# A change to a kernel

A Trainium2 kernel in raw Bass. Each change is traced through the code before it is run; then its result is given, and at the end why.

## The inputs

From the reference program:

~~~python
D_MODEL = 1024
BATCH = 1
SEQ = 256
DEPTH = 2
CHUNK = 64
N_A_LAYERS = DEPTH // 2
N_B_LAYERS = DEPTH - N_A_LAYERS
MIX_WIDTH = D_MODEL
MEM_TOKENS = 256
MEM_HEADS = 4
MEM_WIDTH = D_MODEL // 4
MEM_HEAD_DIM = MEM_WIDTH // MEM_HEADS
A_WIDTH = MIX_WIDTH - MEM_WIDTH
A_HEADS = 4
A_HEAD_DIM = A_WIDTH // A_HEADS
A_CONV = 4
B_HEAD_DIM = 64
B_HEADS = A_WIDTH // B_HEAD_DIM
B_WIDTH = B_HEADS * B_HEAD_DIM
BAND_CHUNKS = 9
BAND = BAND_CHUNKS * CHUNK
KV_PAD = BAND - CHUNK
MAX_REL = 128
REL_SIZE = MAX_REL + CHUNK
D_FF = ((8 * D_MODEL // 3 + 127) // 128) * 128
FFN_CONV = 3
A_IN = 4 * A_WIDTH + 2 * A_HEADS + MEM_WIDTH
B_IN = B_WIDTH + MEM_WIDTH
EPS = 1e-6
GRID_W = 64
CTX_LEN = 256
NA_HEADS = 8
NA_HEAD_DIM = 64
NA_WIDTH = NA_HEADS * NA_HEAD_DIM
NA_KH = 8
NA_KW = 16
HG_HEADS = 4
HG_KEY_DIM = 128
HG_VAL_DIM = 128
HG_KEY = HG_HEADS * HG_KEY_DIM
HG_VAL = HG_HEADS * HG_VAL_DIM
HG_CHUNK = 32
D_FF_2 = 2816
CONV_W = 3
N_EVEN = (DEPTH + 1) // 2
N_ODD = DEPTH // 2
def setup_inputs(seed=0):
    out = dict(first_inputs(seed))
    for name, value in second_inputs(seed + 1).items():
        if name != "x":
            out[name + "_2"] = value
    return out
def setup_inputs(seed=0):
    import zlib
    import numpy as np
    out = dict(_drawn_inputs(seed))
    spreads = {}
    factors = {'a_conv_b': 6.293,
     'ffn_conv_b': 3.687,
     'norm_mix_w_2': 4.556,
     'norm_ffn_w_2': 5.873,
     'na_rpb_2': 8.0,
     'hg_lb_logits_2': 8.0,
     'hg_norm_w_2': 8.0,
     'od_conv_b_2': 64.0,
     'ffn_conv_b_2': 8.0,
     'final_norm_w_2': 8.228}
    for name, (base, spread) in spreads.items():
        noise = np.random.default_rng([zlib.crc32(name.encode()), seed]).standard_normal(out[name].shape)
        drawn = base * np.exp(spread * noise) if base else spread * noise
        out[name] = __import__('jax').numpy.asarray(drawn.astype(out[name].dtype))
    for name, factor in factors.items():
        out[name] = (out[name] * factor).astype(out[name].dtype)
    return out
~~~

## The kernel

This version passes the check below. Parts that the changes do not touch are left out, as marked.

~~~python
import concourse.bass as bass
from concourse import mybir
from contextlib import ExitStack
FP = mybir.dt.float32
FR = mybir.dt.float32r
U32 = mybir.dt.uint32
ACT = mybir.ActivationFunctionType
ALU = mybir.AluOpType
AXX = mybir.AxisListType.X
P = 128
D = 1024
KB = D // P
T = 256
# ... lines 14 to 62 left out
        self.unit, self.kind, self.half, self.src = unit, kind, half, src
        self.number, self.banked, self.filled = number, banked, filled
def plan():
    jobs, unit, number, banked, last, ada, seen, split = {}, 0, 0, 0, [], {}, 0, [0]
# ... lines 67 to 79 left out
        jobs[name] = out
        unit += units
    return jobs, unit, last, ada, split
JOBS, NU, LAST, ADA, SPLIT = plan()
# ... lines 84 to 95 left out
def ahead(v):
    return v + 2 + FILLS.get(v + 2, 0)
# ... lines 98 to 134 left out
def build(nc, io, out):
    JN = JOBS
    with ExitStack() as ctx:
# ... lines 138 to 161 left out
        rs = sb("rs", [P, T])
# ... lines 163 to 190 left out
        ctx_t = [idle(1536, T), idle(1792, T)]
# ... lines 192 to 194 left out
        sq = area(arena_floats - KB * T, KB, T)
# ... lines 196 to 220 left out
        f_y = area(8704, 2, T)
# ... lines 222 to 237 left out
        gain_sq = area(2048, KB, P)
# ... lines 239 to 274 left out
        Dn = [psum(f"D{i}") for i in range(4)]
# ... lines 276 to 315 left out
        def ffn_bank(i, r, f):
            if f == 3 and isinstance(i, int) and i == 0:
                return (L[0], L[1], Dn[2], Dn[3])[r]
            return FB[i if isinstance(i, int) and i < 2 else 2][r]
        NARROW = ([Dn[0], Dn[1]], [Dn[2][:, 0:T], Dn[2][:, T:512]], [N0[:, 0:T], Dn[3][:, 0:T]])
        WIDE = ([Dn[0], Dn[1], M0], [Dn[2][:], Dn[3][:]], [N0[:, 0:T]])
        ld = {n: sem(f"ld_{n}") for n in ("x", "vec", "con", "gate", "ctx", "band", "nbias", "hcons", "finw", "crow")}
# ... lines 323 to 325 left out
        raw_used = [sem(f"raw_used{i}") for i in range(RING)]
        unit_hi = sem("unit_hi")
        job_done, job_evac = sem("job_done"), sem("job_evac")
        out_done = sem("out_done")
# ... lines 330 to 336 stand in the diff
            "at_sc", "at_max", "at_exp", "at_nrm", "at_tp", "at_pt", "at_o", "hgf_sig", "hgq_silu",
            "c_row_ready", "xt_turned", "xt_copied", "gate_turned", "gate_copied", "od_half", "od_low", "fin_sq", "fin_rv", "fin_rs", "lb_in", "lb_exp", "hg_fg", "hg_g", "hg_b", "hg_bd", "hg_e", "hg_kd", "hg_att", "hg_kdt",
            "hg_am", "hg_u", "hg_st", "hg_o", "hg_sq", "hg_rv", "hg_rs", "hg_sc", "hg_tr", "hg_h", "od_h")}
# ... lines 340 to 346 left out
        def evacuated(name):
            j = JOBS[name][0]
            return j.banked
# ... lines 350 to 353 left out
        def finished(name):
            return JOBS[name][-1].number + 1
        block = ctx.enter_context(nc.Block())
        @block.sync
        def _(sp):
# ... lines 359 to 367 left out
            sp.dma_start(gw[:], io["gate"]).then_inc(ld["gate"], 16)
# ... lines 369 to 385 left out
        def _(gp):
            def add_squares(stat_number):
                two, done = sq[:, 0:2, :], GP_SIX.index(stat_number)
                for i in (1, 2):
                    gp.wait_ge(R["sq_done"], 4 * stat_number + i + 1)
                    if i == 2:
                        gp.wait_ge(R["sq_pair"], 2 * done + 1)
                    nc.gpsimd.tensor_tensor(two, two, sq[:, 2 * i:2 * i + 2, :], ALU.add).then_inc(R["sq_pair"], 1)
                gp.wait_ge(R["sq_pair"], 2 * done + 2)
                nc.gpsimd.tensor_tensor(sq[:, 0, :], sq[:, 0, :], sq[:, 1, :], ALU.add).then_inc(R["sq_six"], 1)
# ... lines 396 to 415 left out
            nc.gpsimd.tensor_tensor(gain_sq, fin_g, fin_g, ALU.mult).then_inc(R["gain_sq"], 1)
            gp.wait_ge(R["gain_sq"], 1)
            nc.gpsimd.tensor_scalar(gain_sq, gain_sq, EPS, 1.0 / D, ALU.add, ALU.mult).then_inc(R["gain_sq"], 1)
            gp.wait_ge(R["h_lo_done"], KB * 7)
# ... lines 420 to 423 left out
            gp.wait_ge(R["mix_lo_done"], MIX["od"])
            gp.dma_start(final_rows, io["finw"]).then_inc(ld["finw"], 16)
            add_squares(7)
# ... lines 427 to 433 stand in the diff
                    act.wait_ge(job_done, prior_job(v))
                A.activation(whi[weight_slot(v)][:], raw[v % RING][:], ACT.Copy).then_inc(unit_hi, 1)
            def rows_out():
                name, j = MODS[copied[0]]
                if copied[0] % 4 == 3:
                    act.wait_ge(*used(j.unit))
                    if copied[0] > 3:
                        act.wait_ge(R["ada_turned"], copied[0] // 4)
                    A.activation(ada_row[:], m_rows, ACT.Copy).then_inc(R["ada_out"], 1)
                copied[0] += 1
            def upto(v):
                while made[0] <= min(v, NU - 1):
                    if made[0] not in ADA_UNITS:
                        hi(made[0])
                    made[0] += 1
            def jobs(name, after=None):
                for n, j in enumerate(JOBS[name]):
                    upto(ahead(j.unit))
                    if after:
                        if LAST[j.unit] == j.number + 1:
                            upto(ahead(j.unit) + 1)
                        act.wait_ge(job_evac, j.banked + 1)
                        after(n, j)
# ... lines 457 to 462 stand in the diff
                A.activation(dst, var[:], ACT.Sqrt).then_inc(R["rs_done"], 1)
            def stat(src, ready):
                for i in range(4):
                    act.wait_ge(*ready(i))
                    square(src, i)
                root()
            def apply(shift=None, col=0, before=None):
                base = KB * applied[0]
                applied[0] += 1
                if before:
                    act.wait_ge(job_done, before)
                for k in range(KB):
                    act.wait_ge(R["t_done"], base + k + 1)
                    dst = h_hi[:, k, col:col + T]
                    if shift is None:
                        A.activation(dst, t[:, k, :], ACT.Copy).then_inc(R["h_hi_done"], 1)
                    else:
                        A.activation(dst, t[:, k, :], ACT.Identity, bias=shift(k)).then_inc(R["h_hi_done"], 1)
            def ffn_parts(n):
                return lambda i: (R["x_ready"], 4 * n + i + 1)
            def rows_hi(g, i, col=0):
                for c in (2 * i, 2 * i + 1):
                    A.activation(h_hi[:, c, col:col + T], x[:, c, :], ACT.Identity, scale=g(c)) \
                        .then_inc(R["h_hi_done"], 1)
            def attention(tl, t0, g0, banks, beside={}, after={}, extra={}):
                pairs = len(tl) // 2
                SB_, PT_, OB = banks
                for s in range(pairs + 3):
# ... lines 491 to 501 left out
                    for i in (2 * s, 2 * s + 1):
# ... lines 503 to 512 left out
                        if kind == 1 and j in after:
                            act.wait_ge(job_evac, j.banked + 1)
# ... lines 515 to 537 left out
            def ffn(name, f, func, token_rows=False, each_block=None):
# ... lines 539 to 541 left out
                def wh(r, b, turn):
                    v = unit(2 + b, r)
                    act.wait_ge(raw_full[v % RING], turn * (16 * each) + 16 * (v // RING + 1))
                    act.wait_ge(job_done, turn * (3 * TURN) + (j0 + 3 * (2 + b) + r - SLOTS + 1))
                    A.activation(whi[(w0 + r) % SLOTS][:], raw[v % RING][:], ACT.Copy).then_inc(unit_hi, 1)
                def low(i, r, number):
                    if r % 2 == 0:
                        act.wait_ge(R["ffn_half"], i * 2 + (2 * NI * f + r // 2 + 1))
                    else:
                        act.wait_ge(job_done, number + 1)
# ... lines 552 to 565 left out
                def gate(i):
                    act.wait_ge(R["ffn_y"], i + (f * NI + 1))
                    A.activation(f_s, f_y, func).then_inc(R["ffn_act"], 1)
                def hidden(i, down, to=hd_hi[:]):
                    act.wait_ge(R["ffn_h"], i + (f * NI + 1))
                    if down is not None:
                        act.wait_ge(job_done, down)
# ... lines 573 to 653 left out
            def q_silu(n, j):
                dst = (aq if n < 3 else ak)[:, 2 * (n % 3):2 * (n % 3) + 2, :]
                A.activation(dst, m_y[n % 2], ACT.Silu).then_inc(R["q_silu"], 1)
            def o_sig(n, j):
                dst = ao[:, 2 * n:2 * n + 2, :]
                A.activation(dst, dst, ACT.Sigmoid).then_inc(R["o_sig"], 1)
# ... lines 660 to 682 left out
            def output_gate(n):
                j = JOBS["a_o"][n]
                act.wait_ge(job_evac, j.banked + 1)
# ... lines 686 to 688 left out
            for h in range(MH + 1):
# ... lines 690 to 697 left out
                if h:
# ... lines 699 to 702 left out
                    A.activation(m_sq[:, 0, :], Dn[2][:, 0:T], ACT.Square).then_inc(R["ml_sq"], 1)
# ... lines 704 to 722 left out
            for i in range(4):
                b2 = slice(2 * i, 2 * i + 2)
                A.activation(ctx_sq[:, b2, :], t[:, b2, :], ACT.Square).then_inc(R["cx_sq"], 1)
# ... lines 726 to 729 left out
            def a_rows(n, j):
                square(x, n)
                rows_hi(lambda k: vc("ffn_g", k), n)
            jobs("a_out", a_rows)
            upto(JOBS["ffn0"][2].unit)
# ... lines 735 to 742 stand in the diff
            upto(JOBS["kv_v0"][0].unit)
            root()
            act.wait_ge(R["cx_rv"], 1)
            A.activation(rs2, rs2, ACT.Sqrt).then_inc(R["cx_rs"], 1)
# ... lines 747 to 750 left out
            def ctx_hi(k, b):
                act.wait_ge(R["ctx_t"], k + 1)
                shift = mod[:].rearrange("p a b c -> p (a b c)")[:, bass.ds(2 * k + 1, 1)]
                A.activation(h_all[:, bass.ds(k, 1), 2 * T:3 * T], ctx_t[b % 2].unsqueeze(1), ACT.Identity, bias=shift) \
                    .then_inc(R["h_hi_done"], 1)
            attention(T_B, len(T_A), 2, NARROW, BESIDE_B)
            upto(JOBS["b_out"][2].unit)
            def b_rows(n, j):
                square(x, n)
                rows_hi(lambda k: vc("ffn_g", KB + k), n)
                upto(JOBS["b_out"][3].unit)
            jobs("b_out", b_rows)
            upto(JOBS["ffn1"][2].unit)
            root()
# ... lines 765 to 772 stand in the diff
            apply(lambda k: mod[:, 0, k, 0:1])
            upto(JOBS["e_hq0"][0].unit)
            def f_sig(d, h):
                A.activation(hf[d][:, h, :], hf[d][:, h, :], ACT.Sigmoid).then_inc(R["hgf_sig"], 1)
            def silu(a):
                A.activation(a, a, ACT.Silu).then_inc(R["hgq_silu"], 1)
            def of(name, half=0):
                act.wait_ge(job_evac, JOBS[name][half].banked + 1)
            jobs("e_ff0", lambda n, j: f_sig(0, n if j.half == 0 else 1))
            act.wait_ge(R["v1_done"], 1)
            A.activation(rs2, v1, ACT.Sqrt, scale=EPS).then_inc(R["rs1_done"], 1)
            jobs("e_fb0", lambda n, j: f_sig(1, n if j.half == 0 else 1))
            rows_out()
            jobs("e_hq0", lambda n, j: silu(hq[:, 0:2, :]))
            def turned_keys(e):
                act.wait_ge(R["hg_att"], e + 1)
                A.activation(s_kt.rearrange("p a b -> p (a b)"), Dn[1][:], ACT.Copy).then_inc(R["hg_kdt"], 1)
# ... lines 790 to 849 left out
                    h = e // 2 - 2
                    act.wait_ge(R["hg_h"], h + 1)
                    A.activation(mix_hi[:, 4 + h, :], hf[0][:, h, T:512], ACT.Copy).then_inc(R["mix_hi_done"], 1)
# ... lines 853 to 859 stand in the diff
            for _ in range(4):
# ... lines 861 to 868 stand in the diff
            def od_rests(j):
                n = WIDE_BANK[j.number]
                for c, b in enumerate(wide_banks(j)):
                    if c == 0:
                        act.wait_ge(R["od_half"], n + 1)
                    else:
                        act.wait_ge(job_done, j.number + 1)
                    if c == 0 and n > 1:
                        act.wait_ge(job_evac, j.banked - 1)
                    A.activation(od_low[n % 2][:, c, :], b[:, 0:T], ACT.Copy).then_inc(R["od_low"], 1)
            for n, j in enumerate(JOBS["o_b"]):
                upto(ahead(j.unit))
# ... lines 881 to 888 left out
            for n, j in enumerate(JOBS["o_cu"]):
                upto(j.unit + 2)
                od_rests(j)
                if n and n % 2 == 0:
# ... lines 893 to 899 stand in the diff
                rows_out()
            ffn("ffn3", 3, ACT.Gelu, token_rows=True)
            def row_square(n):
                act.wait_ge(R["x_ready"], 4 * 3 + n + 1)
                A.activation(xt_sq[n], xt[:, n // 2, 512 * (n % 2):512 * (n % 2) + 512], ACT.Square, scale=1.0 / 32.0,
# ... lines 905 to 916 left out
        def _(dve):
            V = nc.vector
            steps, made, stats, applied, rounded = [0], [0], [0], [0], [0]
            def step(ins):
                ins.then_inc(dve_step, 1)
                steps[0] = steps[0] + 1
            def sync():
                dve.wait_ge(dve_step, steps[0])
# ... lines 925 to 929 left out
            def upto(v):
                while made[0] <= min(v, NU - 1):
                    if made[0] not in ADA_UNITS:
                        lo(made[0])
# ... lines 934 to 943 stand in the diff
                        after[n]()
            def both(dst, j):
                n = WIDE_BANK[j.number]
                for c, b in enumerate(wide_banks(j)):
                    dve.wait_ge(R["od_low"], 2 * n + c + 1)
                    ins = V.tensor_tensor(dst[:, c, :], b[:, T:512], od_low[n % 2][:, c, :], ALU.add)
# ... lines 950 to 954 left out
            def stat(dim=D):
                dve.wait_ge(R["ss_done"], stats[0] + 1)
                stats[0] += 1
# ... lines 958 to 960 left out
            def fold(blocks, at, last=False):
                dst = sq[:, 0:blocks, :]
                add = V.tensor_tensor(dst, dst, sq[:, at:at + blocks, :], ALU.add)
                if last:
                    add.then_inc(R["sq_fold"], 1)
# ... lines 966 to 968 left out
            def apply(g, src=None, dst=None, shift=None, col=0, before=None, to_h=True):
                src = x if src is None else src
                dst = t if dst is None else dst
                dve.wait_ge(R["rs_done"], stats[0])
                if before:
                    dve.wait_ge(job_done, before)
# ... lines 975 to 977 left out
                if to_h:
                    for q in range(KB):
                        dve.wait_ge(R["h_hi_done"], rounded[0] + q + 1)
                        a, b = h_lo[:, q, col // T, :], h_hi[:, q, col:col + T].bitcast(FP)
                        if shift is None:
                            V.tensor_tensor(a, t[:, q, :], b, ALU.subtract).then_inc(R["h_lo_done"], 1)
                        else:
                            V.scalar_tensor_tensor(a, t[:, q, :], shift(q), b, ALU.add, ALU.subtract) \
                                .then_inc(R["h_lo_done"], 1)
# ... lines 987 to 989 left out
            def rows_lo(g, i, col=0):
                for c in (2 * i, 2 * i + 1):
                    dve.wait_ge(R["h_hi_done"], rounded[0] + c + 1)
                    V.scalar_tensor_tensor(h_lo[:, c, col // T, :], x[:, c, :], g(c), h_hi[:, c, col:col + T].bitcast(FP),
                                           ALU.mult, ALU.subtract).then_inc(R["h_lo_done"], 1)
                if i == 3:
                    rounded[0] += KB
# ... lines 997 to 1011 left out
            def attention(tl, t0, g0, mixbase, banks, beside={}, evac=None, after={}):
# ... lines 1013 to 1015 left out
                for s in range(pairs + 2):
# ... lines 1017 to 1046 left out
                    for i, kind, j in fillers:
                        if kind == 1:
                            dve.wait_ge(job_done, j.number + 1)
                            evac[j](bank(j)).then_inc(job_evac, 1)
                        if i in after:
                            after[i]()
# ... lines 1053 to 1058 left out
            def residual(name, gate=None, g=None):
                def rows(n):
                    upto(JOBS[name][-1].unit)
                    dve.wait_ge(job_evac, JOBS[name][n].banked + 1)
                    rows_lo(g, n)
                def evac(n, j, b):
                    if gate is None:
# ... lines 1066 to 1071 stand in the diff
                    rows(n - 1)
                    if name == "b_out" and n > 1:
                        dve.wait_ge(R["sq_done"], 4 * stats[0] + n)
# ... lines 1075 to 1081 stand in the diff
                unit, each = ffn_unit(name)
                d0 = SPLIT[JOBS[name][0].unit]
                at = VECS["ffn_conv"][0] + 8 * NI * f
                def wl(r, b, turn):
# ... lines 1086 to 1091 left out
                def columns(b, turn, half):
                    v = column_unit(b)
                    if not half:
# ... lines 1095 to 1114 left out
                def whole(i, r, dst):
                    dve.wait_ge(R["ffn_low"], i * 4 + (4 * NI * f + r + 1))
                    V.tensor_tensor(dst, ffn_bank(i, r, f)[:, T:512], f_a[:, r % 2, :], ALU.add).then_inc(R["ffn_free"], 1)
                def convolve(i, b=None, turn=None):
                    for c in range(2):
# ... lines 1120 to 1123 left out
                        if tapped:
                            if not scaled:
                                V.tensor_tensor(g_, g_, rs[:], ALU.mult).then_inc(R["ffn_g"], 1)
# ... lines 1127 to 1159 left out
                if not scaled:
                    stat()
                    dve.wait_ge(R["rs_done"], stats[0])
# ... lines 1163 to 1207 left out
                if rows is not None:
                    upto(unit(i, 4))
                    return rows(finished(name))
                for n in range(4):
# ... lines 1212 to 1218 stand in the diff
                        step(V.tensor_tensor(part, pair(Dn[n][:]), over_rows(rs[:]), ALU.mult))
                        sync()
                        V.tensor_tensor(dst, dst, part, ALU.add).then_inc(R["x_ready"], 1)
                        if f == 0 and n == 0:
                            upto(unit(i, 4))
                        if g is not None and n:
                            dve.wait_ge(R["x_ready"], 4 * f + n)
                            rows_lo(g, n - 1)
                    else:
                        for c in range(2):
                            dst = x[:, 2 * n + c, :]
                            ins = V.scalar_tensor_tensor(dst, Dn[n][:, c * T:c * T + T], gate(2 * n + c), dst,
                                                         ALU.mult, ALU.add)
                            if c:
                                ins.then_inc(R["x_ready"], 1)
# ... lines 1234 to 1236 left out
                if g is not None:
                    dve.wait_ge(R["x_ready"], 4 * f + 4)
# ... lines 1239 to 1261 left out
            def qk_conv(n, j, b):
                if n >= 2:
                    dve.wait_ge(R["q_silu"], n - 1)
# ... lines 1265 to 1310 left out
            def store_av(n):
                def run(b):
                    if n % 2 == 0:
                        half = P if n == 0 else 0
# ... lines 1315 to 1322 left out
            def output_gate(n):
                j = JOBS["a_o"][n]
                dve.wait_ge(job_done, j.number + 1)
                V.tensor_copy(ao[:, 2 * n:2 * n + 2, :], pair(bank(j)[:])).then_inc(job_evac, 1)
# ... lines 1327 to 1338 left out
            def numerator(h):
                full, half, pr = pieces(h)
# ... lines 1341 to 1351 left out
                dve.wait_ge(R["o_sig"], min(h + 1, 3))
# ... lines 1353 to 1379 left out
            for h in range(MH):
                full, half, pr = pieces(h)
# ... lines 1382 to 1403 left out
                V.tensor_copy(mod_mark[:], ones[:, 0:1]).then_inc(R["mod_ready"], 1)
# ... lines 1405 to 1414 left out
                V.tensor_tensor(rs2, rs2, arena[:, bass.ds(k * T + 3584, T)], ALU.add).then_inc(R["cx_fold"], 1)
# ... lines 1416 to 1527 left out
            def decays(e):
                d = e % 2
                dve.wait_ge(R["hg_g"], e + 1)
                order = (lambda ap: ap[:, ::-1]) if d else (lambda ap: ap)
# ... lines 1532 to 1639 left out
            def noise_columns():
# ... lines 1641 to 1644 left out
                V.tensor_copy(mod_mark[:], ones[:, 0:1]).then_inc(R["mod_ready"], 1)
                dve.wait_ge(R["mod_ready"], 3)
# ... lines 1647 to 1666 left out
            for n, j in enumerate(JOBS["o_b"]):
                upto(ahead(j.unit))
                dve.wait_ge(job_done, j.number + 1)
                dst = ogb[:, 2 * n:2 * n + 2, :]
                if n == 0:
                    V.tensor_copy(dst, pair(bank(j)[:])).then_inc(job_evac, 1)
                else:
                    both(dst, j).then_inc(job_evac, 1)
# ... lines 1675 to 1678 left out
            def short_conv(n):
                dve.wait_ge(job_evac, JOBS["o_cu"][2 * n + 1].banked + 1)
# ... lines 1681 to 1693 left out
            for n, j in enumerate(JOBS["o_cu"]):
                upto(j.unit + 2)
                dve.wait_ge(job_done, j.number + 1)
                c_or_u(n, j, bank(j)).then_inc(job_evac, 1)
                dve.wait_ge(job_evac, j.banked + 1)
# ... lines 1699 to 1706 left out
            def row_update(n, done):
# ... lines 1708 to 1710 left out
                else:
                    dve.wait_ge(job_done, done)
                step(V.tensor_tensor(y_part[n % 2], Dn[n][:], gate_wide[:, c], ALU.mult))
                sync()
                V.tensor_tensor(xt[:, n // 2, c], xt[:, n // 2, c], y_part[n % 2], ALU.add).then_inc(R["x_ready"], 1)
# ... lines 1716 to 1739 left out
        def _(pe):
            mm = nc.tensor.matmul
            stats, h_in = [0], [0]
            def mm3(dst, w, h, start, stop):
                for n, (a, b) in enumerate(((0, 0), (0, 1), (1, 0))):
                    ins = mm(dst, w[a], h[b], start=start and n == 0, stop=stop and n == 2, skip_group_check=True)
                return ins
            def row_cols(src, k, c, n):
                if src == "mix":
# ... lines 1749 to 1755 stand in the diff
                if 0 in parts and begin:
                    if ready is None:
                        pe.wait_ge(*used(j.unit))
                    if j.banked >= 2:
                        pe.wait_ge(job_evac, j.banked - 1)
                b = L[j.banked % 2]
                halves = (0,) if j.kind == "fm2" else parts
                def product(part, k, start, stop, terms=((0, 0), (0, 1), (1, 0))):
                    if j.kind in ("fm", "ffn"):
                        dst = b[:, part * T:part * T + T]
                        W = [q[:, k, part * P:part * P + P] for q in w]
                        H = row_cols(j.src, k, c0, cw)
                    elif j.kind == "fm2":
                        dst = b[:]
                        W = [q[:, k, j.half * P:j.half * P + P] for q in w]
                        H = row_cols(j.src, k, 0, 512)
                    else:
                        dst = b[:, part * 256:part * 256 + 256]
                        at = (c0 if j.kind == "tm" else j.half * T) + part * P
                        W = row_cols(j.src, k, at, P)
                        H = [q[:, k, :] for q in w]
                    for n, (wn, hn) in enumerate(terms):
                        ins = mm(dst, W[wn], H[hn], start=start and n == 0, stop=stop and n == len(terms) - 1,
                                 skip_group_check=True)
                    return ins
                if first and h_base is not None and mid is None:
                    assert j.kind == "fm"
                    for rounded, terms in (("h_hi_done", ((0, 0), (1, 0))), ("h_lo_done", ((0, 1),))):
                        for n, k in enumerate(order):
                            pe.wait_ge(R[rounded], h_base + k + 1)
                            for part in halves:
                                ins = product(part, k, rounded == "h_hi_done" and n == 0 and part == 0,
                                              rounded == "h_lo_done" and n == len(order) - 1, terms)
                elif first:
                    for n, k in enumerate(order):
                        if h_base is not None:
                            pe.wait_ge(R["h_lo_done"], h_base + k + 1)
                        if mixed is not None:
                            pe.wait_ge(R["mix_lo_done"], mixed(k))
                        if ready is not None:
                            ready(k)
                        for part in halves:
                            ins = product(part, k, begin and n == 0 and part == 0, end and n == len(order) - 1)
                        if mid and n % 2:
                            mid(n // 2)
                else:
# ... lines 1802 to 1814 stand in the diff
                        after[n]()
            def turn(n):
                pe.wait_ge(R["ada_out"], n + 1)
                for c in range(2):
# ... lines 1819 to 1831 left out
            def sums(i):
                pe.wait_ge(R["sq_done"], 4 * stats[0] + i + 1)
# ... lines 1834 to 1841 left out
            def last_sums():
# ... lines 1843 to 1846 left out
                if stats[0] == 3:
                    pe.wait_ge(R["sq_fold"], 1)
                else:
                    pe.wait_ge(R["sq_six"], GP_SIX.index(stats[0]) + 1)
                mm(N0[:, 0:T], ones[:, 0:P], sq[:, 0, :], start=True, stop=False)
                pe.wait_ge(R["sq_done"], 4 * stats[0] + 4)
# ... lines 1853 to 1866 left out
            def attention(tl, t0, g0, mixbase, banks, beside={}, after={}, mixed=None, lead=False):
# ... lines 1868 to 1871 left out
                for s in range(pairs + 2):
                    if s < pairs:
                        for i in (2 * s, 2 * s + 1):
# ... lines 1875 to 1877 left out
                            if a["needs"]:
                                pe.wait_ge(job_evac, stored(a["needs"]))
# ... lines 1880 to 1913 left out
            def boundary_sums(i):
                if i == 0:
                    pe.wait_ge(R["gain_sq"], 2)
                pe.wait_ge(R["sq_done"], 4 * stats[0] + i + 1)
# ... lines 1918 to 1928 left out
            def gate_turns(n):
                pe.wait_ge(R["mod_ready"], 5)
# ... lines 1931 to 1936 left out
            def ffn(name, f, mid=None, behind=sums, token_rows=False, then=None, behind_loop=None):
# ... lines 1938 to 1943 left out
                def rest(w, bank, part):
# ... lines 1945 to 1947 left out
                    ins.then_inc(job_done if part else R["ffn_half"], 1)
                def weights(slot):
                    return [q[slot][:].rearrange("p (k n) -> p k n", n=256) for q in (whi, wlo)]
                def first_chunk():
                    pe.wait_ge(*used(jl[0].unit))
                    if f == 3:
                        pe.wait_ge(job_evac, jl[0].filled)
                    w = weights(w0)
                    if f < 2:
                        for k in range(KB):
                            pe.wait_ge(R["h_lo_done"], h_in[0] + k + 1)
# ... lines 1959 to 1966 left out
                    for k in range(KB):
                        pe.wait_ge(R["h_hi_done"], h_in[0] + k + 1)
# ... lines 1969 to 1972 left out
                    for k in range(KB):
                        pe.wait_ge(R["h_lo_done"], h_in[0] + k + 1)
                        for part in range(2):
                            ins = mm(ffn_bank(0, part, f)[:, 0:T], w[0][:, k, part * P:part * P + P], h_all[:, k, 0:T],
                                     start=False, stop=k == KB - 1, skip_group_check=True)
                            if k == KB - 1:
                                ins.then_inc(job_done if part else R["ffn_half"], 1)
                    h_in[0] += KB
                def chunk(unit_used, slot, i, which):
                    pe.wait_ge(*unit_used)
                    w = weights(slot)
                    for part in range(2):
                        r = 2 * which + part
                        if isinstance(i, int) and i == 1 and part == 0 and which == 0:
                            pe.wait_ge(R["rv_done"], stats[0])
# ... lines 1988 to 1997 left out
                def down(unit_used, slot, i, first=False):
# ... lines 1999 to 2001 left out
                    if token_rows:
# ... lines 2003 to 2007 left out
                        ins.then_inc(job_done, 1)
# ... lines 2009 to 2015 left out
                    ins.then_inc(job_done, 1)
                def last_down():
# ... lines 2018 to 2022 left out
                    if token_rows:
                        for n in range(4):
                            at, c = (n // 2) * P, 512 * (n % 2)
                            for kt in range(2):
                                ins = mm3(Dn[n][:], [q[:, kt, at:at + P] for q in (mix_hi, mix_lo)],
                                          [q[:, kt, c:c + 512] for q in w], False, kt == 1)
                            ins.then_inc(R["down_done"] if n < 3 else job_done, 1)
                        return
                    for c in range(KB):
                        for kt in range(2):
                            ins = mm3(Dn[c // 2][:, (c % 2) * T:(c % 2) * T + T],
                                      [q[:, kt, c * P:c * P + P] for q in w],
# ... lines 2035 to 2040 stand in the diff
                first_chunk()
                if then:
                    then()
                if token_rows:
                    pe.wait_ge(R["xt_copied"], 4)
                pe.wait_ge(job_evac, jl[0].filled)
# ... lines 2047 to 2083 left out
            def gate_products():
                pe.wait_ge(ld["gate"], 16)
# ... lines 2086 to 2107 left out
            def scores(h):
                full, half, pr = pieces(h)
# ... lines 2110 to 2122 left out
            pe.wait_ge(R["q_silu"], 6)
# ... lines 2124 to 2128 left out
            for h in range(MH):
                full, half, pr = pieces(h)
# ... lines 2131 to 2137 left out
                weighted(Dn[3][:, 0:T], lambda s: v_one[:, s, h * P:h * P + P]).then_inc(R["ml_num"], 1)
# ... lines 2139 to 2157 left out
            def ctx_sums():
                pe.wait_ge(R["cx_fold"], KB + 1)
                mm(m_rows, ones[:, 0:P], rs2, start=True, stop=True).then_inc(R["cx_ss"], 1)
# ... lines 2161 to 2163 left out
            pe.wait_ge(R["rs_done"], stats[0])
            for tb in range(2):
                ins = mm(Dn[2][:, tb:tb + 1], rs[0:1, tb * P:tb * P + P], ones[0:1, 0:1], start=True, stop=True)
            ins.then_inc(R["rs_turn"], 1)
# ... lines 2168 to 2173 left out
            def split_entry(ja, jb):
# ... lines 2175 to 2182 left out
                pe.wait_ge(job_evac, jb.banked - 1)
                pe.wait_ge(R["h_lo_done"], h_in[0])
# ... lines 2185 to 2188 left out
                for k in range(KB):
                    pe.wait_ge(R["h_hi_done"], h_in[0] + k + 1)
# ... lines 2191 to 2344 left out
    by_name.update(b_q2=np.stack([bw[2], bo[0], bo[1]]))
# ... lines 2346 to 2426 left out
~~~

## The check

Each version is built for the chip and then run in the instruction-level simulator with its race detector on. The run must end, and the outputs must be finite and agree with the reference within bounds. A version can fail by a data race, a semaphore race, a deadlock, NaN or inf, wrong values, a read of memory that it has not written, or a refusal by the build. The simulator fills memory that was never written with NaN and refuses most reads of bytes that still belong to an earlier tile.

## Change 1, to the kernel above

~~~diff
--- before.py
+++ after.py
@@ -330,7 +330,7 @@
         dve_step, act_step = sem("dve_step"), sem("act_step")
         R = {n: sem(n) for n in (
             "ones_set", "sc_clear", "pick_clear", "ml_fold", "cc_ready", "rows_clear", "ada_out", "ada_turned", "ctx_hi", "ctx_lo", "piece_hi", "piece_lo", "sq_done", "sq_pair", "sq_six", "ss_done", "rv_done", "rs_done", "t_done",
-            "h_hi_done", "h_lo_done", "rs_turn", "ctx_t", "gain_sq", "cx_sq", "cx_fold", "cx_ss", "cx_rv", "cx_rs", "sq_fold", "x_ss", "v1_done", "rs1_done", "x_ready", "mod_ready", "q_silu", "o_sig",
+            "h_hi_done", "h_lo_done", "rs_turn", "ctx_t", "gain_sq", "cx_sq", "cx_fold", "cx_ss", "cx_rv", "cx_rs", "sq_fold", "x_ss", "v1_done", "rs1_done", "x_ready", "x_six", "down_six", "res_half", "mod_ready", "q_silu", "o_sig",
             "gate_parts", "gate_copy", "gate_T", "gate_in", "gate_e", "gate_l", "row_ready", "em_exp", "em_ready",
             "acol_T", "acol_ready", "ml_s", "ml_arg", "ml_e", "ml_mask", "ml_p", "ml_num", "ml_sq", "ml_ss",
             "ml_post", "ml_rv", "ml_rs", "ml_h", "mix_hi_done", "mix_lo_done", "ffn_half", "ffn_low", "ffn_free", "ffn_y", "ffn_g", "ffn_tap", "ffn_h", "ffn_act", "hdh_done", "hdl_done", "down_done",
@@ -427,7 +427,7 @@
         @block.scalar
         def _(act):
             A = nc.scalar
-            made, stats, applied, copied = [0], [0], [0], [0]
+            made, stats, applied, copied, sixes = [0], [0], [0], [0], [0]
             def hi(v):
                 act.wait_ge(raw_full[v % RING], 16 * (v // RING + 1))
                 if prior_job(v):
@@ -457,6 +457,20 @@
             def square(src, i):
                 A.activation(sq[:, 2 * i:2 * i + 2, :], src[:, 2 * i:2 * i + 2, :], ACT.Square) \
                     .then_inc(R["sq_done"], 1)
+            def square_last(*ready):
+                sixes[0] += 1
+                act.wait_ge(R["x_six"], sixes[0])
+                A.activation(sq[:, 6, :], x[:, 6, :], ACT.Square)
+                act.wait_ge(*ready)
+                A.activation(sq[:, 7, :], x[:, 7, :], ACT.Square).then_inc(R["sq_done"], 1)
+            def residual_squares(name):
+                js = JOBS[name]
+                for n, j in enumerate(js):
+                    upto(ahead(j.unit))
+                    if n < 3:
+                        act.wait_ge(job_evac, j.banked + 1)
+                        square(x, n)
+                square_last(job_evac, js[3].banked + 1)
             def root(dst=rs[:]):
                 stats[0] += 1
                 act.wait_ge(R["rv_done"], stats[0])
@@ -735,8 +749,11 @@
             root()
             ffn("ffn0", 0, ACT.Silu)
             for i in range(4):
-                act.wait_ge(R["x_ready"], i + 1)
-                square(x, i)
+                if i < 3:
+                    act.wait_ge(R["x_ready"], i + 1)
+                    square(x, i)
+                else:
+                    square_last(R["x_ready"], i + 1)
                 rows_hi(lambda k: vc("kv_g", k), i)
             for i in range(4):
                 rows_hi(lambda k: vc("mix_g", KB + k), i, T)
@@ -765,8 +782,11 @@
             act.wait_ge(R["mod_ready"], 1)
             ffn("ffn1", 1, ACT.Silu, each_block=ctx_hi)
             for i in range(4):
-                act.wait_ge(R["x_ready"], 4 + i + 1)
-                square(x, i)
+                if i < 3:
+                    act.wait_ge(R["x_ready"], 4 + i + 1)
+                    square(x, i)
+                else:
+                    square_last(R["x_ready"], 4 + i + 1)
             root()
             for _ in range(3):
                 rows_out()
@@ -853,7 +873,7 @@
             jobs("e_nq")
             jobs("e_nv0")
             attention(T_N, len(T_A) + len(T_B), 10, WIDE, BESIDE_N)
-            jobs("e_out", lambda n, j: square(x, n))
+            residual_squares("e_out")
             root()
             act.wait_ge(R["mod_ready"], 2)
             apply(lambda k: mod[:, 0, 24 + k, 0:1])
@@ -861,8 +881,11 @@
                 rows_out()
             ffn("ffn2", 2, ACT.Gelu)
             for i in range(4):
-                act.wait_ge(*ffn_parts(2)(i))
-                square(x, i)
+                if i < 3:
+                    act.wait_ge(*ffn_parts(2)(i))
+                    square(x, i)
+                else:
+                    square_last(*ffn_parts(2)(i))
             root()
             act.wait_ge(R["mod_ready"], 3)
             apply(lambda k: mod[:, 1, k, 0:1])
@@ -893,7 +916,7 @@
                     o_round(n // 2 - 1)
             upto(JOBS["o_out"][2].unit)
             o_round(3)
-            jobs("o_out", lambda n, j: square(x, n))
+            residual_squares("o_out")
             root()
             apply(lambda k: mod[:, 1, 24 + k, 0:1])
             for _ in range(4):
@@ -934,10 +957,13 @@
                     made[0] += 1
             def bank(j):
                 return L[j.banked % 2]
-            def jobs(name, evac, after={}, rest_behind=()):
+            def jobs(name, evac, after={}, rest_behind=(), early_half={}):
                 for n, j in enumerate(JOBS[name]):
                     upto(ahead(j.unit) - (n in rest_behind))
-                    dve.wait_ge(job_done, j.number + 1)
+                    if n in early_half:
+                        early_half[n](bank(j))
+                    else:
+                        dve.wait_ge(job_done, j.number + 1)
                     evac(n, j, bank(j)).then_inc(job_evac, 1)
                     upto(ahead(j.unit))
                     if n in after:
@@ -1066,6 +1092,9 @@
                         dst = x[:, 2 * n:2 * n + 2, :]
                         return V.tensor_tensor(dst, dst, pair(b[:]), ALU.add)
                     d = [x[:, 2 * n + c, :] for c in range(2)]
+                    if n == 3:
+                        dve.wait_ge(job_done, j.number + 1)
+                        return V.scalar_tensor_tensor(d[1], b[:, T:512], gate(7), d[1], ALU.mult, ALU.add)
                     step(V.scalar_tensor_tensor(d[0], b[:, 0:T], gate(2 * n), d[0], ALU.mult, ALU.add))
                     return V.scalar_tensor_tensor(d[1], b[:, T:512], gate(2 * n + 1), d[1], ALU.mult, ALU.add)
                 def behind(n):
@@ -1075,7 +1104,12 @@
                         fold(2, 2 * n - 2)
                         if n == 3:
                             fold(1, 1, True)
-                jobs(name, evac, {} if g is None else {n: (lambda n=n: behind(n)) for n in range(1, 4)})
+                def six(b):
+                    dve.wait_ge(R["res_half"], 1 if name == "e_out" else 2)
+                    V.scalar_tensor_tensor(x[:, 6, :], b[:, 0:T], gate(6), x[:, 6, :], ALU.mult, ALU.add) \
+                        .then_inc(R["x_six"], 1)
+                jobs(name, evac, {} if g is None else {n: (lambda n=n: behind(n)) for n in range(1, 4)},
+                     early_half={} if gate is None else {3: six})
                 if g is not None:
                     rows(3)
             def ffn(name, f, offsets, gate=None, scaled=True, g=None, early=None, rows=None, looped=None, each_block=None, tail=None):
@@ -1212,7 +1246,23 @@
                     if n < 3:
                         dve.wait_ge(R["down_done"], 3 * f + n + 1)
                     else:
-                        dve.wait_ge(job_done, finished(name))
+                        for c in range(2):
+                            if c == 0:
+                                dve.wait_ge(R["down_six"], f + 1)
+                            else:
+                                dve.wait_ge(job_done, finished(name))
+                            dst, y = x[:, 6 + c, :], Dn[3][:, c * T:c * T + T]
+                            if gate is None:
+                                step(V.tensor_tensor(f_y[:, c, :], y, rs[:], ALU.mult))
+                                sync()
+                                ins = V.tensor_tensor(dst, dst, f_y[:, c, :], ALU.add)
+                            else:
+                                ins = V.scalar_tensor_tensor(dst, y, gate(6 + c), dst, ALU.mult, ALU.add)
+                            ins.then_inc(R["x_ready" if c else "x_six"], 1)
+                        if g is not None:
+                            dve.wait_ge(R["x_ready"], 4 * f + n)
+                            rows_lo(g, n - 1)
+                        continue
                     if gate is None:
                         dst = x[:, 2 * n:2 * n + 2, :]
                         part = f_y if n % 2 else f_g
@@ -1749,7 +1799,7 @@
                     return [q[:, k, c:c + n] for q in (mix_hi, mix_lo)]
                 return [h_hi[:, k, c:c + n], h_lo[:, k, :, :] if n > T else h_lo[:, k, c // T, c % T:c % T + n]]
             def job(j, first=False, h_base=None, mixed=None, parts=(0, 1), order=range(KB), mid=None, begin=True, end=True,
-                    ready=None):
+                    ready=None, half=False):
                 s = weight_slot(j.unit)
                 w = [r[s][:].rearrange("p (k n) -> p k n", n=256) for r in (whi, wlo)]
                 c0, cw = {"lat": (0, T), "lat2": (T, T), "mix": (0, T), "ctx": (T, T), "both": (0, 512)}[j.src]
@@ -1802,13 +1852,15 @@
                     for part in halves:
                         for k in range(KB):
                             ins = product(part, k, k == 0, k == KB - 1)
+                        if half and part == 0:
+                            ins.then_inc(R["res_half"], 1)
                 if 1 in parts and end:
                     ins.then_inc(job_done, 1)
             def jobs(name, fresh=False, after={}, mixed=None, order=range(KB), mid=None, begun={}):
                 for n, j in enumerate(JOBS[name]):
                     rest = [k for k in order if k not in begun.get(n, ())]
                     job(j, n in begun or n == 0 and (fresh or mixed is not None), h_in[0] if fresh else None, mixed,
-                        order=rest, mid=mid, begin=n not in begun)
+                        order=rest, mid=mid, begin=n not in begun, half=n == 3 and name in ("e_out", "o_out"))
                     if n == 0 and fresh:
                         h_in[0] += KB
                     if n in after:
@@ -2035,6 +2087,8 @@
                                       [q[:, kt, :] for q in (mix_hi, mix_lo)], False, kt == 1)
                         if c % 2 and c < KB - 1:
                             ins.then_inc(R["down_done"], 1)
+                        if c == 6:
+                            ins.then_inc(R["down_six"], 1)
                         if c == 5 and behind:
                             behind(0)
                     ins.then_inc(job_done, 1)
~~~

### Trace

1. The hunks in order.
- Semaphores: adds `x_six`, `down_six`, `res_half` to `R`.
- ScalarE state: adds counter `sixes`.
- ScalarE `square_last` and `residual_squares`: read `x[:, 6]`, `x[:, 7]`, write `sq[:, 6]`, `sq[:, 7]`, wait on `x_six`, `job_evac`, increment `sq_done`.
- After `ffn0`, `ffn1`, `ffn2`: the fourth square becomes `square_last(R["x_ready"], ...)`.
- `e_out`, `o_out` on ScalarE: `residual_squares` replaces `jobs(...)`.
- VectorE `jobs`: `early_half[n](bank(j))` replaces the `job_done` wait for that n.
- VectorE `residual.evac`: for n == 3 with a gate, waits `job_done` and updates `x[:, 7]` from `b[:, T:512]`.
- VectorE `six`: waits `res_half`, reads `b[:, 0:T]`, updates `x[:, 6]`, increments `x_six`.
- VectorE `ffn` tail, n == 3: reads `Dn[3][:, 0:T]` after `down_six`, then `Dn[3][:, T:512]` after `job_done`; uses `f_y`, `rs`.
- TensorE `job`/`jobs`: increments `res_half` after part 0 of job 3 of `e_out` and `o_out`.
- TensorE `last_down`: increments `down_six` at `c == 6`.

2. Layout of `Dn[3]`. It is made by `psum(f"D{i}")` and addressed as `Dn[2][:, T:512]` and `Dn[n][:, c * T:c * T + T]`, so it holds 512 columns, with T = 256. At fp32 that is 2048 bytes per partition, exactly one bank of 2 KiB. Columns 0..255 are bytes 0..1023, columns 256..511 are bytes 1024..2047. Both halves therefore lie in the same bank. The helper `psum` is left out, but the destinations are matmul outputs over `c * P:c * P + P` weights, 128 output partitions, all four quadrants.

3. TensorE `last_down`, run for f = 0 (`token_rows` false). The destination is `Dn[c // 2][:, (c % 2) * T:(c % 2) * T + T]`.
- c = 0, 1: `Dn[0]`, both halves; `down_done` goes to 1 after c = 1.
- c = 2, 3: `Dn[1]`; `down_done` = 2.
- c = 4, 5: `Dn[2]`; `down_done` = 3.
- c = 6: `Dn[3][:, 0:256]`, 2 × 3 = 6 matmuls; the last carries the new `down_six` increment, value 1.
- c = 7: `Dn[3][:, 256:512]`, 6 more matmuls; the last carries `job_done`.
In the passing code every signal to VectorE came after an odd c, that is after the whole bank was finished. The new signal comes at an even c, with six matmuls into the same bank still queued and no `pe.wait_ge` between c = 6 and c = 7.

4. VectorE tail for f = 0, n = 3, c = 0. It runs `dve.wait_ge(R["down_six"], f + 1)` with value 1, then `V.tensor_tensor(f_y[:, c, :], y, rs[:], ALU.mult)` or the `scalar_tensor_tensor` form, with `y = Dn[3][:, 0:256]`. Question: is this read ordered against the c = 7 matmuls writing `Dn[3][:, 256:512]`? The read waits only on `down_six`, which fires at the end of c = 6. It is thus ordered after c = 6 but not after c = 7, since the `job_done` wait now comes only at c == 1 of the inner loop, behind this read. In the other direction, TensorE has no wait on `x_six` or `dve_step` before c = 7. The earlier waits on `down_done` 1, 2, 3 concern c ≤ 5. No semaphore orders the read and the c = 7 writes in either direction.

5. Does the disjoint column range make this harmless? The Trainium skill, "PSUM — Partial Sum Buffer", states that a TensorE write and a VectorE read on one bank and quadrant collide even when they touch different columns, that the hardware does not arbitrate, and that guarding has to be by bank and quadrant, not by address. Both accesses span partitions 0..127 of the bank of `Dn[3]`. The check counts a PSUM bank conflict as a data race. The missing order is structural, so it holds whichever of the two happens to run first. This is a fault, first met at the end of `ffn0`, and again for f = 1 (`down_six` = 2) and f = 2 (`down_six` = 3).

6. The `res_half` path has the same shape. For job 3 of `e_out`, the final `else` branch of `job` runs part 0 into `b[:, 0:256]`, increments `res_half` to 1, then runs part 1 into `b[:, 256:512]` of the same `L[j.banked % 2]`, 8 × 3 = 24 matmuls, with no wait. VectorE `six` waits `res_half` ≥ 1 and reads `b[:, 0:T]` at once; `job_done` is waited only afterwards in `evac`. Same bank, all quadrants, no order: a second conflict, repeated for `o_out` at value 2. It lies later than `ffn0` in program order.

7. Count of `x_six`. ScalarE calls `square_last` after `ffn0` (wait 1), `ffn1` (2), `e_out` (3), `ffn2` (4), `o_out` (5). VectorE increments in the tails of f = 0, 1, in `six` for `e_out`, in the tail of f = 2, in `six` for `o_out`: the same five, all from one engine. For f = 3, `rows is not None` returns before the loop and TensorE returns in the `token_rows` branch before `down_six`. The counts match, so no deadlock arises here. The calls that pass `gate` to `residual` are left out.

8. Count of `x_ready` and `sq_done`. The tail still increments `x_ready` once for n = 3, at c = 1, so 4 per FFN. The wait `4 * f + n` = 3 for f = 0 guards `rows_lo(g, 2)` on `x[:, 4:6]`, written at n = 2. `square_last` increments `sq_done` once, keeping 4 per statistic. Both totals are unchanged.

9. ScalarE side accesses. `rows_hi(..., 3)` reads `x[:, 6]` after the `x_six` wait and `x[:, 7]` after the `x_ready` wait, both inside `square_last`. The square into `sq[:, 6]` carries no increment of its own and is covered only by the increment on the next instruction; the PSUM page calls the ScalarE queue strict FIFO, and whether that also fixes completion order for two SBUF writes the Trainium skill does not say. At most this is a possible further race, later than the read in step 4, since it waits on `x_six`. `residual_squares` drops the extra `upto(ahead(j.unit) + 1)`; later `upto` calls catch up through `made`, and whether TensorE needs that unit sooner depends on `plan`, which is left out.

10. Operands. Each new VectorE instruction takes one PSUM tensor input and writes SBUF, shapes [128, 256] against `rs[:]` and `f_y[:, c, :]`. `f_y[:, c]` is written, then `sync()`, then read. Three more semaphores are a small growth; the full total cannot be formed from the printed lines. No refusal follows from these.

11. Weighing. The unordered VectorE read of `Dn[3][:, 0:256]` against the c = 7 matmuls into `Dn[3][:, 256:512]` exists on every schedule and comes first, at the end of `ffn0`. The `L` bank conflict in `e_out` and `o_out` follows it, and the unsignalled `sq[:, 6]` write is only possible. The semaphore counts balance. The forecast is a data race in the form of a PSUM bank conflict on `Dn[3]`.

Verdict before the run: it fails with a data race (chance of passing: 8 in 100).

### Result

The version failed with a data race.

~~~text
PsumBankConflict: PSUM bank conflict (core 0): DVE READ(D3) and the earlier PE WRITE(D3) both use PSUM bank 5, partitions 0-31, and nothing orders them: the earlier instruction is PE instruction #2423 and engine DVE is only synchronized with PE instructions through #2417.
Prior Instruction I-9327 :  PE Matmult out=[dt.float32@D3_set+256:[[512, 128], [1, 256]]] in=[dt.float32r@mix_hi_set+256:[[2048, 128], [1, 256]], dt.float32r@wlo2_set+1920:[[2048, 128], [1, 128]]] start_tensor_calc=False stop_tensor_calc=True tile_size=(128, 128) tile_position=(0, 0)  update:S[job_done]++1
Current Instruction I-4043 : DVE TensorTensor wait:S[down_six]>=1 out=[dt.float32@arena_set+8704:[[14848, 128], [1, 256]]] in=[dt.float32@D3_set:[[512, 128], [1, 256]], dt.float32@rs_set:[[256, 128], [1, 256]]] op=AluOpType.mult  update:S[dve_step]++1
~~~

## Trying a fix

Steps 4 and 5 found this. The message's DVE TensorTensor waiting on `down_six` >= 1 reads D3 in bank 5; PE instruction #2423, I-9327, writes D3 from column 256 and carries `job_done`, while DVE is synchronized only through #2417, six matmuls earlier. Step 6 names the same slip behind `res_half`.

~~~diff
--- before.py
+++ after.py
@@ -1855,4 +1855,5 @@
                         if half and part == 0:
                             ins.then_inc(R["res_half"], 1)
+                            pe.wait_ge(R["x_six"], half)
                 if 1 in parts and end:
                     ins.then_inc(job_done, 1)
@@ -1861,5 +1862,6 @@
                     rest = [k for k in order if k not in begun.get(n, ())]
                     job(j, n in begun or n == 0 and (fresh or mixed is not None), h_in[0] if fresh else None, mixed,
-                        order=rest, mid=mid, begin=n not in begun, half=n == 3 and name in ("e_out", "o_out"))
+                        order=rest, mid=mid, begin=n not in begun,
+                        half={"e_out": 3, "o_out": 5}.get(name, 0) if n == 3 else 0)
                     if n == 0 and fresh:
                         h_in[0] += KB
@@ -2090,4 +2092,5 @@
                         if c == 6:
                             ins.then_inc(R["down_six"], 1)
+                            pe.wait_ge(R["x_six"], (1, 2, 4)[f])
                         if c == 5 and behind:
                             behind(0)
~~~

TensorE now writes the second half of the bank only after VectorE has read the first, at `x_six` 1, 2, 4 in the FFNs and 3, 5 in `e_out`, `o_out`; block 6 can still be squared before block 7 arrives. The new risk is a deadlock, if VectorE needs the unfinished job before it reaches `x_six`, likely in a left-out `lo`. The visible order shows no such cycle, but the unsignalled `sq[:, 6]` write and the left-out tail lines remain uncertain. Chance of passing: 77 in 100.

The patched version passed the check.

The pass confirms that the new waits order both bank halves and that the forecast's deadlock, a guess at the left-out `lo`, did not arise; the patched version was not run on a chip. The patch cures the fault. It gives up overlapping the second half's matmuls with VectorE's read and update of block 6, and also waits for the SBUF add where `gate` is None. The `res_half` hunks were not tested alone.

## Why change 1 failed

The rule comes from the Trainium skill, "PSUM — Partial Sum Buffer": two engines that access one bank and quadrant at the same time collide even at disjoint columns. Before the change, `dve.wait_ge(job_done, finished(name))` preceded any read of `Dn[3]` in this tail, and the `job_done` wait in VectorE's `jobs` did the same for `b`. A chip would be harmed: by that page, an overlap raises `PSUM_COLLISION` and colliding reads mostly return wrong data.

The trace in hindsight. Steps 3 to 5 decided it and hold. One side remark was false: step 10 says that each new VectorE instruction takes one PSUM tensor input, but `V.tensor_tensor(dst, dst, f_y[:, c, :], ALU.add)` reads only SBUF; its conclusion that no refusal follows is not affected.

The second conflict, step 6, was not reached in the failing run; the patched version closes it with its own wait on `x_six`, so no run showed it alone. Step 9's doubts, the unsignalled `sq[:, 6]` write and the dropped `upto`, remain in the patched version, so the check accepts them there; that settles nothing about the chip. Step 2 rested on the left-out `psum`; the message confirms a 512-column fp32 tile. Step 7 rested on left-out `residual` calls; the patched version, whose TensorE also waits for all five values of `x_six`, ran to the end, which bears its count out.

To carry over. When a change signals a reader early, after part of a PSUM tile is finished, check whether the matmuls still queued write the same bank and quadrant; disjoint columns do not protect, so the remaining part needs another bank or other quadrants, or its matmuls have to wait for the read, or the read needs the later signal.
